# A change to a kernel

A Trainium2 kernel in Tile. Each change is traced through the code before it is run; then its result is given, and at the end why.

## The inputs

From the reference program:

~~~python
D_MODEL = 1024
BATCH = 1
SEQ = 1024
DEPTH = 2
MIX_WIDTH = D_MODEL
M_HEADS = 4
M_HEAD_DIM = (MIX_WIDTH // 2) // M_HEADS
M_WIDTH = M_HEADS * M_HEAD_DIM
A_HEADS = 8
A_HEAD_DIM = (MIX_WIDTH - M_WIDTH) // A_HEADS
A_WIDTH = A_HEADS * A_HEAD_DIM
D_FF = 4 * D_MODEL
CONV_WIDTH = 5
M_CHUNK = 64
DILATED_PATTERNS = ((128, 1), (512, 4), (2048, 16))
BAND_BLOCK = 64
ROPE_THETA = 10000.0
NORM_EPS = 1e-6
NEG_INF = -1e30
IN_SPLITS = (M_WIDTH, M_WIDTH, M_WIDTH, M_WIDTH, 2 * M_HEADS, 2 * M_HEADS, A_WIDTH, A_WIDTH, A_WIDTH)
IN_WIDTH = 4 * M_WIDTH + 4 * M_HEADS + 3 * A_WIDTH
kernel_name = "hybrid_mlstm_dilated_attn_encoder"
_drawn_inputs = setup_inputs
def setup_inputs(seed: int = 0) -> dict:
    key = jax.random.key(seed)
    ks = jax.random.split(key, 13)
    f32 = jnp.float32
    nrm = lambda k, shape: jax.random.normal(k, shape, f32)
    x = nrm(ks[0], (BATCH, SEQ, D_MODEL))
    norm1_g = 1.0 + 0.02 * nrm(ks[1], (DEPTH, D_MODEL))
    w_in = nrm(ks[2], (DEPTH, D_MODEL, IN_WIDTH)) * D_MODEL ** -0.5
    conv_w = nrm(ks[3], (DEPTH, CONV_WIDTH, 2 * M_WIDTH)) * CONV_WIDTH ** -0.5
    gate_i_b = 0.1 * nrm(ks[4], (DEPTH, 2 * M_HEADS))
    gate_f_b = (jnp.tile(jnp.linspace(3.0, 6.0, M_HEADS, dtype=f32), 2)[None, :]
                + 0.1 * nrm(ks[5], (DEPTH, 2 * M_HEADS)))
    head_norm_g = 1.0 + 0.02 * nrm(ks[6], (DEPTH, M_WIDTH))
    w_out = nrm(ks[7], (DEPTH, MIX_WIDTH, D_MODEL)) * MIX_WIDTH ** -0.5
    norm2_g = 1.0 + 0.02 * nrm(ks[8], (DEPTH, D_MODEL))
    w_up = nrm(ks[9], (DEPTH, D_MODEL, D_FF)) * D_MODEL ** -0.5
    w_down = nrm(ks[10], (DEPTH, D_FF, D_MODEL)) * D_FF ** -0.5
    final_g = 1.0 + 0.02 * nrm(ks[11], (D_MODEL,))
    return {"x": x, "norm1_g": norm1_g, "w_in": w_in, "conv_w": conv_w,
            "gate_i_b": gate_i_b, "gate_f_b": gate_f_b, "head_norm_g": head_norm_g,
            "w_out": w_out, "norm2_g": norm2_g, "w_up": w_up, "w_down": w_down,
            "final_g": final_g}
def setup_inputs(seed=0):
    import zlib
    import numpy as np
    out = dict(_drawn_inputs(seed))
    spreads = {}
    factors = {'norm1_g': 3.377,
     'gate_i_b': 25.262,
     'head_norm_g': 5.574,
     'final_g': 8.077,
     'norm2_g': 3.002}
    for name, (base, spread) in spreads.items():
        noise = np.random.default_rng([zlib.crc32(name.encode()), seed]).standard_normal(out[name].shape)
        drawn = base * np.exp(spread * noise) if base else spread * noise
        out[name] = __import__('jax').numpy.asarray(drawn.astype(out[name].dtype))
    for name, factor in factors.items():
        out[name] = (out[name] * factor).astype(out[name].dtype)
    return out
~~~

## The kernel

This version passes the check below. Parts that the changes do not touch are left out, as marked.

~~~python
import math
from contextlib import contextmanager
import numpy as np
import concourse.bacc as bacc
import concourse.bass as bass
import concourse.tile as tile
from concourse import mybir
from concourse.bass_utils import run_bass_kernel_spmd
from concourse.masks import make_identity
F32 = mybir.dt.float32
F32R = mybir.dt.float32r
AF = mybir.ActivationFunctionType
ALU = mybir.AluOpType
AX = mybir.AxisListType
PSUM = bass.MemoryType.PSUM
P = 128
D = 1024
S = 1024
KD = D // P
HALF = 512
DEPTH = 2
MH = 4
AH = 8
FF = 4096
NFF = FF // P
FCH = 8
NCH = NFF // FCH
POS = 1
NC = S // P
EPS = 1e-6
NEG = -1e30
KSCALE = 1.0 / math.sqrt(128.0)
def bc(ap, shape):
    return ap.to_broadcast(shape)
class Trunk:
    def __init__(self, tc, a, out):
        self.tc = tc
        self.nc = tc.nc
        self.a = a
        self.out = out
    def order(self, pool, tags):
        for tag, w, bufs in tags:
            pool.tile([P, w], F32, name=f"{tag}_", tag=tag, bufs=bufs)
    def tables(self, after):
        with self.tc.issue_after(after.ins):
            self.nc.scalar.preload_act_table_set("natural_log_exp_and_others")
    def ya(self, name, shape=(P, S), dt=F32):
        pool, tag = self.pools[self.L % 2]
        return pool.tile(list(shape), dt, name=name, tag=tag, bufs=KD)
    def yb(self, name, shape=(P, S), dt=F32):
        pool, tag = self.pools[1 - self.L % 2]
        return pool.tile(list(shape), dt, name=name, tag=tag, bufs=KD)
    def wload(self, src):
        raw = self.wp.tile([P, 4, P], F32, name="wr", tag="wr", bufs=3)
        self.nc.sync.dma_start(raw, src)
        return self.wsplit(raw)
    def wsplit(self, raw):
        nc = self.nc
        with self.tc.high_priority(400):
            wh = self.wp.tile([P, 4, P], F32R, name="wh", tag="wh", bufs=3)
            nc.scalar.copy(wh, raw)
            wl = self.wp.tile([P, 4, P], F32R, name="wl", tag="wl", bufs=3)
            nc.gpsimd.tensor_tensor(out=wl, in0=raw, in1=wh.bitcast(F32), op=ALU.subtract)
        return wh, wl
    def mm3(self, ps, w, j, xhl, t, start, stop):
        wh, wl = w
        xh, xl = xhl
        sl = slice(t * HALF, (t + 1) * HALF)
        nc = self.nc
        nc.tensor.matmul(ps, wh[:, j, :], xh[:, sl], start=start, stop=False)
        nc.tensor.matmul(ps, wh[:, j, :], xl[:, sl], start=False, stop=False)
        nc.tensor.matmul(ps, wl[:, j, :], xh[:, sl], start=False, stop=stop)
    def pj2(self):
        return [self.pj.tile([P, HALF], F32, name="pj", tag="pj", bufs=3) for _ in range(2)]
    def sumsq(self, acc, x, t, first, eng=None):
        nc = self.nc
        sl = slice(t * HALF, (t + 1) * HALF)
        if first:
            nc.scalar.activation(acc[:, sl], x, AF.Square)
        else:
            sq = self.nrm.tile([P, HALF], F32, name="sq", tag="sq", bufs=2)
            nc.scalar.activation(sq, x, AF.Square)
            (eng or (nc.gpsimd, nc.vector)[t]).tensor_tensor(out=acc[:, sl], in0=acc[:, sl], in1=sq, op=ALU.add)
    def rsqrt(self, r, src, v, tmp, scale=1.0, bias=0.0, fast=False):
        nc = self.nc
        nc.scalar.activation(r, src, AF.Ln, scale=scale, bias=bias)
        nc.scalar.activation(r, r, AF.Exp, scale=-0.5)
        if fast:
            nc.vector.tensor_scalar(out=v, in0=src, scalar1=scale, scalar2=EPS, op0=ALU.mult, op1=ALU.add)
        elif v is not src:
            nc.scalar.activation(v, src, AF.Identity, scale=scale, bias=bias)
        nc.vector.scalar_tensor_tensor(out=tmp, in0=r, scalar=-0.5, in1=r, op0=ALU.mult, op1=ALU.mult)
        nc.vector.tensor_tensor(out=tmp, in0=tmp, in1=v, op=ALU.mult)
        nc.vector.scalar_tensor_tensor(out=r, in0=tmp, scalar=1.5, in1=r, op0=ALU.add, op1=ALU.mult)
    def rms_part(self, r, acc, a, b, more=(), fast=False):
        nc = self.nc
        ps = self.pj.tile([P, HALF], F32, name="pj", tag="pj", bufs=3)[:, 0:b - a]
        sums = [acc[:, a:b], *more]
        for i, x in enumerate(sums):
            nc.tensor.matmul(ps, self.ones, x, start=i == 0, stop=i == len(sums) - 1)
        v, tmp = [self.nrm.tile([P, HALF], F32, name="sq", tag="sq", bufs=2)[:, 0:b - a] for _ in range(2)]
        self.rsqrt(r[:, a:b], ps, v, tmp, 1.0 / D, self.eps, fast)
    def rms(self, acc):
        nc = self.nc
        r = self.nrm.tile([P, S], F32, name="r", tag="r", bufs=2)
        for t in range(2):
            self.rms_part(r, acc, t * HALF, (t + 1) * HALF)
        return r
    def norm(self, xT, g, order, L):
        nc = self.nc
        acc = self.nrm.tile([P, S], F32, name="acc", tag="r", bufs=2)
        hs = [None] * KD
        ins = []
        def squares(d):
            for t in range(2):
                self.sumsq(acc, xT[d][:, t * HALF:(t + 1) * HALF], t, d == order[0],
                           nc.vector if L == 0 and d >= 3 else None)
        for d in order:
            hi = self.hlp.tile([P, S], F32R, name="hh", tag="hh", bufs=KD)
            lo = self.yb("hl", dt=F32R)
            cuts = (0, S) if L == 0 and d > 0 else (0, HALF, S)
            for a, b in zip(cuts, cuts[1:]):
                ins.append(nc.scalar.activation(hi[:, a:b], xT[d][:, a:b], AF.Copy, scale=g[:, d:d + 1]).ins)
                nc.vector.scalar_tensor_tensor(out=lo[:, a:b], in0=xT[d][:, a:b], scalar=g[:, d:d + 1],
                                               in1=hi[:, a:b].bitcast(F32), op0=ALU.mult, op1=ALU.subtract)
            hs[d] = hi, lo
            if L > 0:
# ... lines 128 to 133 left out
    def evac_r(self, out, ps, r, t):
        with self.tc.high_priority(400):
            self.nc.vector.tensor_tensor(out=out, in0=ps, in1=r[:, t * HALF:(t + 1) * HALF], op=ALU.mult)
    def proj(self, L, n, hs):
        ps = self.pj2()
        for i in range(2):
            w = self.wload(self.a["w_in"][L, n, :, 4 * i:4 * i + 4])
            for t in range(2):
                for j in range(4):
                    k = 4 * i + j
                    self.mm3(ps[t], w, j, hs[k], t, k == 0, k == KD - 1)
        return ps
    def gates(self, L, hs, acc, pl, order):
        nc = self.nc
        n_ = [0]
        def T():
            n_[0] += 1
            tag, bufs = (("G", 7),)[0]
            return pl.tile([P, S], F32, name=f"g{n_[0]}", tag=tag, bufs=bufs)
        ps = [self.mx.tile([P, HALF], F32, name="ps", tag="s", bufs=2) for _ in range(2)]
# ... lines 154 to 166 left out
        for t_, base, col, val in ((rsF, 1.0, 0, 0.0), (rsB, 1.0, P - 1, 0.0),
                                   (ngF, 0.0, 0, NEG), (ngB, 0.0, P - 1, NEG)):
            nc.gpsimd.memset(t_, base)
            nc.gpsimd.memset(t_[:, col::P], val)
        z = T()
        for t in range(2):
# ... lines 173 to 175 left out
        nc.scalar.activation(y, z, AF.Abs)
        nc.scalar.activation(y, y, AF.Exp, scale=-1.0)
        nc.vector.tensor_scalar(out=u, in0=y, scalar1=1.0, scalar2=None, op0=ALU.add)
        nc.scalar.activation(lf, u, AF.Ln)
        nc.vector.scalar_tensor_tensor(out=lf, in0=z, scalar=0.0, in1=lf, op0=ALU.min, op1=ALU.subtract)
        nc.vector.scalar_tensor_tensor(out=u, in0=u, scalar=-1.0, in1=y, op0=ALU.add, op1=ALU.subtract)
        nc.vector.tensor_tensor(out=lf, in0=lf, in1=u, op=ALU.add)
# ... lines 183 to 185 left out
        nc.scalar.activation(lfF, lfa, AF.Copy, scale=mF)
        nc.scalar.activation(lfB, lfa, AF.Copy, scale=mB)
# ... lines 188 to 194 left out
        MF, MB = y, u
# ... lines 196 to 198 left out
        MT = self.ya("MT")
        nc.scalar.activation(MB, MB, AF.Copy, scale=mB)
        nc.vector.scalar_tensor_tensor(out=MT, in0=MF, scalar=mF, in1=MB, op0=ALU.mult, op1=ALU.add)
        def tiny(w=NC):
            n_[0] += 1
            return pl.tile([P, w], F32, name=f"t{n_[0]}", tag=f"t{n_[0]}")
# ... lines 205 to 229 left out
        nc.scalar.activation(fl, fl, AF.Exp, scale=-1.0)
        nat = self.gnat.tile([P, 3, NC, 8], F32, name="nat", tag="nat", bufs=1)
        for i, src in enumerate((e, w, fl)):
            pt = self.mx.tile([P, NC, 32], F32, name="pt", tag="s", bufs=2)
# ... lines 234 to 237 left out
    def m_proj(self, L, h, hs, r, mp):
        nc = self.nc
        base = 1 + 4 * h
        so = mp.tile([P, S], F32, name="so", tag=f"so{h % 2}", bufs=1)
# ... lines 242 to 245 left out
        for i in range(2):
            ps = self.proj(L, base + 1 + i, hs)
            z = mp.tile([P, S + 4], F32, name="z", tag="z", bufs=3)
# ... lines 249 to 252 left out
            c = mp.tile([P, S], F32, name="c", tag="qk", bufs=4)
# ... lines 254 to 260 left out
        for c, eng in zip(qk[::-1], (nc.vector, nc.gpsimd)):
            sg = mp.tile([P, S + 4], F32, name="sg", tag="z", bufs=3)
# ... lines 263 to 272 left out
        zv = mp.tile([P, S + 4], F32, name="zv", tag="z", bufs=3)
        for t in range(2):
            self.evac_r(zv[:, t * HALF:(t + 1) * HALF], ps[t], r, t)
        v1 = mp.tile([P, NC, P + 1], F32, name="v1", tag=f"v1{h % 2}", bufs=1)
        nc.gpsimd.memset(v1[:, :, P:P + 1], 1.0)
        for g in range(2):
            pt = self.mx.tile([P, 4, P], F32, name="pt", tag="s", bufs=2)
# ... lines 280 to 283 left out
    def m_head(self, L, h, prj, gt, mp):
# ... lines 285 to 287 left out
        G = lambda nm, shape: mp.tile(shape, F32, name=nm, tag="G", bufs=7)
        E, qi, dec = [], [], []
        for d in range(2):
# ... lines 291 to 300 left out
            dc = mp.tile([P, NC], F32, name="dec", tag="dec", bufs=4)
# ... lines 302 to 307 left out
        for g in range(2):
            pt = self.mx.tile([P, 4, P], F32, name="pt", tag="s", bufs=2)
# ... lines 310 to 312 left out
        for g in range(2):
            pt = self.mx.tile([P, 4, P], F32, name="pt", tag="s", bufs=2)
# ... lines 315 to 320 left out
        H = [G("H", [P, NC, P + 2])[:, :, 0:P + 1] for d in range(2)]
        C = [None, None]
        pn = [None, None]
        for i in range(NC):
            for d in range(2):
                row = d * MH + h
                c = i if d == 0 else NC - 1 - i
                if i % 3 == 0:
                    pn[d] = self.mx.tile([P, 3, P + 1], F32, name="pn", tag="o", bufs=2)
# ... lines 330 to 337 left out
                if i < NC - 1:
                    wv = mp.tile([P, P + 1], F32, name="wv", tag="wv", bufs=3)
                    nc.scalar.activation(wv, v1[:, c], AF.Copy, scale=nat[:, 1, c, row:row + 1])
                    pk = self.mx.tile([P, P + 1], F32, name="pk", tag="t", bufs=1)
                    nc.tensor.matmul(pk, kn[:, c], wv, start=True, stop=True)
                    Cn = mp.tile([P, P + 1], F32, name="C", tag=f"C{d}", bufs=2)
                    if i == 0:
# ... lines 345 to 350 left out
    def m_tail(self, L, h, prj, gt, H, mp):
        nc = self.nc
        so, nat = prj[2], gt[2]
        for d in range(2):
            row = d * MH + h
            den = mp.tile([P, NC], F32, name="den", tag="den", bufs=2)
# ... lines 357 to 359 left out
            nc.vector.reciprocal(den, den)
            (nc.vector, nc.gpsimd)[d].tensor_tensor(out=H[d][:, :, 0:P], in0=H[d][:, :, 0:P],
                                                    in1=den.unsqueeze(2).to_broadcast([P, NC, P]), op=ALU.mult)
        hsum = H[0][:, :, 0:P]
        nc.vector.tensor_tensor(out=hsum, in0=hsum, in1=H[1][:, :, 0:P], op=ALU.add)
        sq = H[1][:, :, 0:P]
        nc.scalar.activation(sq, hsum, AF.Square)
        v, rr, tmp = [mp.tile([P, NC], F32, name=f"v{i}", tag=f"v{i}", bufs=2) for i in range(3)]
        nc.vector.tensor_reduce(out=v, in_=sq, axis=AX.X, op=ALU.add)
        nc.vector.tensor_scalar(out=v, in0=v, scalar1=1.0 / P, scalar2=EPS, op0=ALU.mult, op1=ALU.add)
        self.rsqrt(rr, v, v, tmp)
        nc.vector.tensor_tensor(out=hsum, in0=hsum, in1=rr.unsqueeze(2).to_broadcast([P, NC, P]), op=ALU.mult)
        y = self.ytile(h)
        for g in range(2):
            pt = self.mx.tile([P, 4, P], F32, name="pt", tag="s", bufs=2)
            for c in range(4):
                nc.tensor.transpose(pt[:, c], hsum[:, 4 * g + c], self.ident)
            sl = slice(g * HALF, (g + 1) * HALF)
            nc.vector.scalar_tensor_tensor(out=y[g], in0=pt.rearrange("p c t -> p (c t)"),
                                           scalar=self.hg[:, L, h:h + 1], in1=so[:, sl],
                                           op0=ALU.mult, op1=ALU.mult)
    def ytile(self, k):
        if k % 2 == 0:
            for t in range(2):
                self.Y[k // 4][t].append(self.ya("y", (P, 2, HALF)))
        return [self.Y[k // 4][t][k % 4 // 2][:, k % 2] for t in range(2)]
    def rope(self, ps, tabs, dst, pool, tag, bufs):
        nc = self.nc
        swap = [(i + 16) % 32 for i in range(32)]
        for t in range(2):
            c = pool.tile([P, HALF], F32, name="rc", tag=tag, bufs=bufs)
            s = pool.tile([P, HALF], F32, name="rs", tag=tag, bufs=bufs)
            with self.tc.high_priority(400):
                nc.vector.tensor_tensor(out=c, in0=ps[t], in1=tabs[0][t], op=ALU.mult)
                nc.vector.stream_shuffle(out=s, in_=ps[t], mask=swap)
            nc.gpsimd.tensor_tensor(out=s, in0=s, in1=tabs[1][t], op=ALU.mult)
            o, view = dst(t)
            nc.vector.tensor_tensor(out=o, in0=view(c), in1=view(s), op=ALU.add)
    @contextmanager
    def in_order(self):
        traced = self.nc.cur_bb.bb.instructions
        start = len(traced)
        yield
        last = None
        for ins in traced[start:]:
            if ins.engine == mybir.EngineType.PE:
                if last is not None:
                    self.tc.add_manual_dep(ins, last.name, mybir.DependencyInfo(
                        mybir.DependencyClass.NoSync, mybir.DependencyReason.DATA), reason="in_order")
                last = ins
    def a_proj(self, L, n, hs, ps):
        ps += self.pj2()
        for i in range(2):
            w = self.wload(self.a["w_in"][L, n, :, 4 * i:4 * i + 4])
            for t in range(2):
                for j in range(4):
                    k = 4 * i + j
                    self.mm3(ps[t], w, j, hs[k], t, k == 0, k == KD - 1)
                    if k < KD - 1 or t == 0:
                        yield
    def a_kq(self, L, p, hs, tabs, kk, qq, pool, tag, bufs):
        base = 1 + 4 * MH + 3 * p
        ps = []
        yield from self.a_proj(L, base, hs, ps)
        same = lambda x: x
# ... lines 425 to 427 left out
        yield from self.a_proj(L, base + 1, hs, ps)
        q4 = qq.rearrange("p (T r i) -> p T i r", T=NC, r=4)
        nat = lambda x: x.rearrange("p (T i r) -> p T i r", T=4, r=4)
        self.rope(ps, tabs, lambda t: (q4[:, 4 * t:4 * t + 4], nat), pool, tag, bufs)
        yield
    def a_v(self, r, ap, ps):
        nc = self.nc
        W = S + P
        vt = ap.tile([P, W], F32, name="vt", tag="p230", bufs=1)
        nc.gpsimd.memset(vt[:, 0:64], 0.0)
        nc.gpsimd.memset(vt[:, S + 64:W], 0.0)
        for t in range(2):
            self.evac_r(vt[:, 64 + t * HALF:64 + (t + 1) * HALF], ps[t], r, t)
        return vt
    def a_qkv(self, L, p, hs, r, tabs, ap, res):
        res += [ap.tile([P, S], F32, name=n, tag=f"{n}{p % 2}", bufs=1) for n in ("qq", "kk")]
        yield from self.a_kq(L, p, hs, tabs, res[1], res[0], ap, "rp", 2)
        ps = []
        yield from self.a_proj(L, 3 + 4 * MH + 3 * p, hs, ps)
        res.append(self.a_v(r, ap, ps))
        yield
    def a_split(self, qkv, ops):
        nc = self.nc
        qq, kk = qkv[:2]
        ks, qd, ql = ops
        for h in range(2):
            a, b = [slice(64 * x, 64 * x + 64) for x in (h, 1 - h)]
            hi = ks[h][a, 64:64 + S]
            nc.scalar.copy(hi, kk[a])
            nc.vector.tensor_tensor(out=ks[h][b, 64:64 + S], in0=kk[a], in1=hi.bitcast(F32), op=ALU.subtract)
            nc.scalar.copy(qd[h][a], qq[a])
            nc.gpsimd.tensor_tensor(out=ql[a], in0=qq[a], in1=qd[h][a].bitcast(F32), op=ALU.subtract)
            nc.scalar.copy(qd[h][b], qq[a])
    def a_scores(self, qkv, ops, pss, T):
        nc = self.nc
        qq, kk = qkv[:2]
        ks, qd, ql = ops
        own = [slice(64 * h, 64 * h + 64) for h in range(2)]
        q = slice(T * P, (T + 1) * P)
        k = slice(T * P, T * P + 256)
        for h in range(2):
            a = own[h]
            nc.tensor.matmul(pss[h][:, 1], qd[h][:, q], ks[h][:, k], start=True, stop=False)
            nc.tensor.matmul(pss[h][:, 1], ql[a, q], ks[h][a, k], start=False, stop=True)
        for h in range(2):
            a = own[h]
            for r in range(4):
                g = slice(32 * r, 32 * r + 32)
                nc.tensor.matmul(pss[h][g, 0], qq[a, T * P + 32 * r:T * P + 32 * r + 32], kk[a, r::4],
                                 start=True, stop=True)
    def a_vt(self, vt, ap, fill):
        nc = self.nc
        v1 = ap.tile([P, NC + 1, P], F32, name="v1", tag="v1", bufs=1)
        v23 = ap.tile([P, 8, P], F32, name="v23", tag="v23", bufs=1)
        jobs = [(v1, i, vt[:, i * P:(i + 1) * P]) for i in range(NC + 1)]
        jobs += [(v23, 2 * rr + jt, vt[:, 64 + 512 * jt + rr:64 + 512 * (jt + 1):4]) for rr in range(4) for jt in range(2)]
        for lo, n in ((0, 4), (4, 4), (8, 1), (9, 4), (13, 4)):
            pt = self.mx.tile([P, 4, P], F32, name="pt", tag="t", bufs=2)
            for i in range(n):
                nc.tensor.transpose(pt[:, i], jobs[lo + i][2], self.ident)
            dst, j = jobs[lo][0], jobs[lo][1]
            nc.scalar.copy(dst[:, j:j + n], pt[:, :n])
            fill(1)
        return v1, v23
    def a_pair(self, p, qkv, ops, ap, more, nxt=None):
# ... lines 493 to 495 left out
        def fill(n):
            for _ in range(n):
                next(more, None)
        def take1(T, o1, p1s):
            for b in range(2):
                for g in range(4):
                    gp = slice(32 * g, 32 * g + 32)
                    nc.tensor.matmul(o1[gp, T % 4], v1[:, T + b, gp], p1s[g // 2][:, b], start=b == 0, stop=b == 1)
            if T % 4 == 3:
                yv = y[T // 4].rearrange("p (T i r) -> p T r i", T=4, r=4)
                ov = o1.rearrange("p T (r i) -> p T r i", r=4)
                for i in range(4):
                    nc.scalar.copy(yv[:, i], ov[:, i])
        if p == 0:
            fill(2)
            v1, v23 = self.a_vt(qkv[2], ap, fill)
        for T in range(NC):
            pss = [self.mx.tile([P, 2, 256], F32, name="ps", tag="s", bufs=2) for _ in range(2)]
            self.a_scores(qkv, ops, pss, T)
            if T == 0:
                if p > 0:
                    v1, v23 = self.a_vt(qkv[2], ap, fill)
                p23 = [ap.tile([P, 2, 4, NC, 32], F32, name=f"p23{h}", tag=f"p23{h}", bufs=1) for h in range(2)]
            sms = []
            for h in range(2):
                sm = ap.tile([P, 2, 256], F32, name="sm", tag="sm", bufs=2)
                nm, l = [ap.tile([P, 1], F32, name=n_, tag=n_, bufs=2) for n_ in ("nm", "l")]
                b0 = 32 * (NC - 1 - T)
                a0 = 480 + 256 * (2 if T == 0 else 0 if T == NC - 1 else 1)
                mk = self.am[:, b0:b0 + 2 * (a0 - b0)].rearrange("p (g w) -> p g w", g=2)[:, :, 0:256]
                nc.vector.tensor_tensor_reduce(out=sm, in0=pss[h], in1=mk, op0=ALU.add, op1=ALU.min, scale=-0.125,
                                               scalar=3e38, accum_out=nm)
                nc.scalar.activation(sm, sm, AF.Exp, scale=-1.0, bias=nm, accum_out=l)
                nc.vector.reciprocal(l, l)
                nc.vector.tensor_scalar(out=sm, in0=sm, scalar1=l, scalar2=None, op0=ALU.mult)
                sms.append(sm)
            if late:
                take1(*late)
            fill(5 if T < NC - 1 else 3)
            if T % 4 == 0:
                o1 = self.mx.tile([P, 4, P], F32, name="o1", tag="o", bufs=1)
            p1s = []
            for h in range(2):
                pt = self.mx.tile([P, 4, P], F32, name="pt", tag="t", bufs=2)
                smf = sms[h].rearrange("p g w -> p (g w)")
                for i in range(4):
                    nc.tensor.transpose(pt[:, i], smf[:, i * P:(i + 1) * P], self.ident)
                p1 = ap.tile([P, 2, P], F32, name="p1", tag="p1", bufs=2)
                nc.scalar.copy(p1, pt[:, 2:4])
                nc.vector.tensor_copy(p23[h][:, :, :, T], pt[:, 0:2].rearrange("p j (r i) -> p j r i", r=4))
                p1s.append(p1)
            late = T, o1, p1s
        if nxt and POS == 0:
            self.a_split(nxt, ops)
        fill(1)
        take1(*late)
        if nxt and POS == 1:
            self.a_split(nxt, ops)
        fill(3)
        for g in range(2):
            o2 = self.mx.tile([P, 2, 256], F32, name="o2", tag="o", bufs=1)
            for rr in range(2):
                r = 2 * g + rr
                for jt in range(2):
                    for g4 in range(4):
                        gp = slice(32 * g4, 32 * g4 + 32)
                        nc.tensor.matmul(o2[gp, rr], v23[:, 2 * r + jt, gp],
                                         p23[g4 // 2][:, jt, r].rearrange("p T i -> p (T i)"),
                                         start=jt == 0, stop=jt == 1)
# ... lines 565 to 567 left out
            if nxt and POS == 2 + g:
                self.a_split(nxt, ops)
            fill(3 if g == 0 else 48)
    def layer(self, L, xT):
# ... lines 572 to 575 left out
        if L > 0:
            for d in range(KD):
                nc.gpsimd.dma_start(self.xd[:, d], xT[d])
        self.Y = [[[], []], [[], []]]
        with tc.tile_pool(name=f"mx{L}", bufs=1, space=PSUM, reuse_waits="tile") as self.mx:
            with tc.tile_pool(name=f"mp{L}", bufs=1, reuse_waits="tile") as mp:
# ... lines 582 to 585 left out
                for h in range(MH):
# ... lines 587 to 589 left out
                    if h == MH - 1:
                        cos = self.nrm.tile([P, S], F32, name="cos", tag="r", bufs=2)
                        tabs = [[cos[:, t * HALF:(t + 1) * HALF] for t in range(2)],
                                [self.nrm.tile([P, HALF], F32, name="sin", tag="sq", bufs=2) for _ in range(2)]]
                        for i in range(2):
                            for t in range(2):
                                sl = slice(t * HALF, (t + 1) * HALF)
                                nc.gpsimd.dma_start(tabs[i][t], a["rope"][:, i, sl])
                                nc.gpsimd.tensor_tensor(out=tabs[i][t], in0=tabs[i][t], in1=r[:, sl], op=ALU.mult)
                    pend = (L, h, prj, gt, self.m_head(L, h, prj, gt, mp), mp)
                qkv, ps = [self.ya(n) for n in ("qq", "kk")], []
                for _ in self.a_kq(L, 0, hs, tabs, qkv[1], qkv[0], mp, "z", 3):
                    pass
                more = self.a_proj(L, 3 + 4 * MH, hs, ps)
                for _ in range(8):
                    next(more)
                self.m_tail(*pend)
                for _ in more:
                    pass
        with tc.tile_pool(name=f"ax{L}", bufs=1, space=PSUM, reuse_waits="tile") as self.mx:
            with tc.tile_pool(name=f"ap{L}", bufs=1, reuse_waits="tile") as ap:
                self.order(ap, (("p230", 2 * S, 1), ("rp", HALF, 2), ("qq1", S, 1), ("kk1", S, 1)))
                ks = [ap.tile([P, S + P], F32R, name="ks", tag=f"ks{h}") for h in range(2)]
                qd = [ap.tile([P, S], F32R, name="qd", tag=f"qd{h}") for h in range(2)]
                ops = ks, qd, ap.tile([P, S], F32R, name="ql", tag="ql")
                for x in ks:
                    for o in (0, S + 64):
                        nc.scalar.activation(x[:, o:o + 64], self.ident[:, 0:64], AF.Copy, scale=0.0)
                self.a_split(qkv, ops)
                self.am = ap.tile([P, 1760], F32, name="am", tag="am")
                nc.gpsimd.dma_start(self.am, a["am"])
                qkv.append(self.a_v(r, ap, ps))
                with self.in_order():
                    for p in range(AH // 2 - 1):
                        nxt = []
                        self.a_pair(p, qkv, ops, ap, self.a_qkv(L, p + 1, hs, r, tabs, ap, nxt), nxt)
                        qkv = nxt
                self.a_pair(AH // 2 - 1, qkv, ops, ap, iter(()))
        with tc.tile_pool(name=f"up{L}", bufs=1, reuse_waits="tile") as self.up:
            self.order(self.up, (("u2", HALF, 4), ("wb", HALF, 4)))
            x2 = [self.yb("x2") for _ in range(KD)]
            for o in range(KD):
                nc.gpsimd.dma_start(x2[o], (a["x"] if L == 0 else self.xd)[:, o])
            early = self.out_early(L, x2)
            with tc.tile_pool(name=f"dn{L}", bufs=1, space=PSUM, reuse_waits="tile") as self.dn:
# ... lines 635 to 639 left out
    def parts(self, src):
        nc = self.nc
        hi, lo = [self.hlp.tile([P, 2, HALF], F32R, name="b", tag="hh", bufs=KD) for _ in range(2)]
        nc.scalar.copy(hi, src)
        nc.vector.tensor_tensor(out=lo, in0=src, in1=hi.bitcast(F32), op=ALU.subtract)
        return hi, lo
    def operand(self, b):
        return [self.parts(x) for x in b]
    def tsum(self, T, a, b, op):
        for j in range(2):
            self.nc.vector.tensor_tensor(out=T[j], in0=a[j], in1=b[j], op=op)
        return self.operand(T)
    def fetch(self, tag, src, m, h):
        if tag == "wa":
            w = [self.wp.tile([P, 4, P], F32, name="wr", tag="wr", bufs=3) for _ in range(3)]
            w.append(self.up.tile([P, 4, P], F32, name="wa", tag="wa"))
        else:
            w = [self.up.tile([P, 4, P], F32, name=tag, tag=tag, bufs=4) for _ in range(4)]
        for q in range(4):
            self.nc.sync.dma_start(w[q], src(q, m, h))
        return w
    def wsum(self, w, out, a, b, op):
        for q in range(4):
            (self.nc.gpsimd, self.nc.vector)[q % 2].tensor_tensor(out=w[out][q], in0=w[a][q], in1=w[b][q], op=op)
    def products(self, ws, parts):
        nc = self.nc
        res = []
        for w in ws:
            self.turn = (self.turn + 1) % 8
            if self.turn < 3 or self.dn is None:
                ps = self.pj.tile([P, HALF], F32, name="pj", tag="pj", bufs=3)
            else:
                ps = self.dn.tile([P, HALF], F32, name="ph", tag="ph", bufs=5)
            wh, wl = self.wsplit(w)
            for k in range(4):
                hi, lo = [x[:, k % 2] for x in parts[k // 2]]
                nc.tensor.matmul(ps, wh[:, k, :], hi, start=k == 0, stop=False)
                nc.tensor.matmul(ps, wh[:, k, :], lo, start=False, stop=False)
                nc.tensor.matmul(ps, wl[:, k, :], hi, start=False, stop=k == 3)
            res.append(ps)
        return res
    def add(self, out, a, b):
        self.nc.vector.tensor_tensor(out=out, in0=a, in1=b, op=ALU.add)
    def seven(self, src, B, op, take, nxt, early=None, end=None):
        near, far = self.sides
        self.sides = far, near
        w = {(0, 0): self.fetch("wa", src, 0, 0)}
        if early:
            w[1, 0], T = early
        else:
            w[1, 0] = self.fetch(near, src, 1, 0)
            T = [self.up.tile([P, 2, HALF], F32, name="T", tag="T", bufs=2) for _ in range(2)]
        w[1, 1] = self.fetch(far, src, 1, 1)
        (B11, B12), (B21, B22) = B
        if not early:
            ps = self.products(w[0, 0], op)
        self.wsum(w, (1, 0), (0, 0), (1, 0), ALU.subtract)
        op = self.tsum(T, B22, B12, ALU.subtract)
        if not early:
            take(1, ps)
        ps = self.products(w[1, 0], op)
        self.wsum(w, (1, 0), (1, 1), (1, 0), ALU.subtract)
        op = self.tsum(T, T, B11, ALU.add)
        take(7, ps)
        ps = self.products(w[1, 0], op)
        op = self.tsum(T, B21, T, ALU.subtract)
        if not early:
            self.wsum(w, (0, 0), (1, 0), (0, 0), ALU.add)
# ... lines 708 to 710 left out
        if not early:
            op = self.tsum(T, B12, B11, ALU.subtract)
            take(4, ps)
            ps = self.products(w[0, 0], op)
        op = self.operand(B21)
        take(4 if early else 5, ps)
        ps = self.products(w[0, 1], op)
        self.wsum(w, (1, 0), (0, 1), (1, 0), ALU.subtract)
        op = self.operand(B22)
        take(2, ps)
# ... lines 721 to 726 left out
    def into(self, x2, fin, early=False):
        u2 = [self.up.tile([P, HALF], F32, name="u2", tag="u2", bufs=4) for _ in range(4)]
        u3 = []
        X = lambda m, t, q: x2[2 * q + m][:, t * HALF:(t + 1) * HALF]
        ends = {4: (1, 0), 2: (0, 0), 3: (0, 1), 6 if early else 5: (1, 1)}
        def take(n, ps):
            if n == 7:
                u3.extend(self.up.tile([P, HALF], F32, name="u3", tag="u3", bufs=4) for _ in range(4))
# ... lines 735 to 757 left out
    def out_early(self, L, x2):
# ... lines 759 to 761 left out
        T = [self.nrm.tile([P, 2, HALF], F32, name="T", tag="r", bufs=2) for _ in range(2)]
        acc, seen = [], [0, 0]
        def fin(o, t):
            if not acc:
                acc.append(self.nrm.tile([P, S], F32, name="acc", tag="r", bufs=2))
                self.B = [[[self.ya("B", (P, 2, HALF)) for _ in range(2)] for _ in range(2)] for _ in range(2)]
            x = x2[o][:, t * HALF:(t + 1) * HALF]
            nc.scalar.activation(self.B[o // 4][t][o % 4 // 2][:, o % 2], x, AF.Copy, scale=self.g2[:, L, o:o + 1])
            self.sumsq(acc[0], x, t, seen[t] == 0, nc.vector)
            seen[t] += 1
        take = self.into(x2, fin, True)
        (B11, B12), _ = self.Y
        op = self.operand(B11)
        ps = []
        for q in range(4):
            w = self.wp.tile([P, 4, P], F32, name="wr", tag="wr", bufs=3)
            nc.sync.dma_start(w, src(q, 0, 0))
            ps += self.products([w], op)
        op = self.tsum(T, B12, B11, ALU.subtract)
        take(1, ps)
        A21 = self.fetch("wb", src, 1, 0)
        ps = []
        for q in range(4):
            w = self.wp.tile([P, 4, P], F32, name="wr", tag="wr", bufs=3)
            nc.sync.dma_start(w, src(q, 1, 1))
            nc.gpsimd.tensor_tensor(out=w, in0=A21[q], in1=w, op=ALU.add)
            ps += self.products([w], op)
        take(5, ps)
        return src, take, (A21, T), acc
    def out_proj(self, early):
        src, take, rest, acc = early
        op = self.seven(src, self.Y, None, take, lambda: None, rest)
        return acc[0], self.operand(self.B[0][0])
    def up_proj(self, L, c, acc, op):
        nc = self.nc
        u = [[[self.up.tile([P, 2, HALF], F32, name="u", tag="u", bufs=8) for _ in range(2)] for _ in range(2)]
             for _ in range(2)]
        C = lambda m, t, q: u[m][t][q // 2][:, q % 2]
        def out(m, t):
            for x in u[m][t]:
                r = self.r2[:, t * HALF:(t + 1) * HALF].unsqueeze(1).to_broadcast([P, 2, HALF])
                nc.vector.scalar_tensor_tensor(out=x, in0=x, scalar=0.0, in1=r, op0=ALU.max, op1=ALU.mult)
                nc.scalar.activation(x, x, AF.Square)
# ... lines 805 to 826 left out
    def down_proj(self, L, c, x2, u, op):
        last = c + 1 == NCH
        fin, end = self.final(x2) if last and L == DEPTH - 1 else (None, None)
        return self.seven(lambda q, m, h: self.a["w_down"][L, 2 * c + h, 2 * q + m], u, op, self.into(x2, fin),
                          lambda: None if last else self.operand(self.B[0][0]), end=end)
    def final(self, x2):
        nc = self.nc
        acc, r = [self.nrm.tile([P, S], F32, name=n, tag="r", bufs=2) for n in ("acc", "r")]
        jobs = []
        def part(o, a, b, first, last):
            x = x2[o][:, a:b]
            sq = acc[:, a:b] if first else self.up.tile([P, HALF], F32, name="sq", tag="u2", bufs=4)[:, 0:b - a]
            nc.scalar.activation(sq, x, AF.Square)
            if o in (1, 3, 5):
                nc.scalar.activation(x, x, AF.Copy, scale=self.gf[:, o:o + 1])
            if last:
                jobs.append((a, b, [sq]))
            elif not first:
                nc.vector.tensor_tensor(out=acc[:, a:b], in0=acc[:, a:b], in1=sq, op=ALU.add)
        def rms(fast=False):
            self.rms_part(r, acc, *jobs[-1], fast)
        def scale():
            a, b, _ = jobs.pop(0)
            for o in range(KD):
                x = x2[o][:, a:b]
                if o in (1, 3, 5):
                    nc.gpsimd.tensor_tensor(out=x, in0=x, in1=r[:, a:b], op=ALU.mult)
                else:
                    nc.vector.scalar_tensor_tensor(out=x, in0=x, scalar=self.gf[:, o:o + 1], in1=r[:, a:b],
                                                   op0=ALU.mult, op1=ALU.mult)
                nc.sync.dma_start(self.out[:, o, a:b], x)
        def fin(o, t):
            part(o, t * HALF, (t + 1) * HALF, o == 1, (o, t) == (KD - 2, 0))
        def end(w, parts):
            ws = []
            for q in range(4):
                if q < 2:
                    s = self.up.tile([P, 2, 4, P], F32R, name="s", tag="T", bufs=2)
                    wh, wl = s[:, 0], s[:, 1]
                else:
                    wh, wl = [self.up.tile([P, 4, P], F32R, name="s", tag="u3", bufs=4) for _ in range(2)]
                nc.scalar.copy(wh, w[q])
                nc.gpsimd.tensor_tensor(out=wl, in0=w[q], in1=wh.bitcast(F32), op=ALU.subtract)
                ws.append((wh, wl))
            n = HALF // 2
            for z in range(2):
                ps = []
                for q in range(4):
                    i = 4 * z + q
                    ps.append((self.pj.tile([P, HALF], F32, name="pj", tag="pj", bufs=3) if i % 8 < 3 else
                               self.dn.tile([P, HALF], F32, name="ph", tag="ph", bufs=5))[:, 0:n])
                    for k in range(4):
                        hi, lo = [x[:, k % 2, z * n:(z + 1) * n] for x in parts[k // 2]]
                        nc.tensor.matmul(ps[q], ws[q][0][:, k], hi, start=k == 0, stop=False)
                        nc.tensor.matmul(ps[q], ws[q][0][:, k], lo, start=False, stop=False)
                        nc.tensor.matmul(ps[q], ws[q][1][:, k], hi, start=False, stop=k == 3)
                    if q == z + 1:
                        rms()
                for q in range(4):
                    a = HALF + z * n
                    self.add(x2[2 * q][:, a:a + n], ps[q], x2[2 * q][:, a:a + n])
                    part(2 * q, a, a + n, False, q == 3)
                if z == 1:
                    rms(True)
                scale()
            scale()
        return fin, end
    def run(self):
        tc, nc, a = self.tc, self.nc, self.a
        nc.scalar.preload_act_table_set("natural_log_exp_and_others")
        with tc.tile_pool(name="cst", bufs=1) as cp, tc.tile_pool(name="wp", bufs=1) as self.wp, \
                tc.tile_pool(name="hl", bufs=1) as self.hlp, tc.tile_pool(name="yx", bufs=1) as yxp, \
                tc.tile_pool(name="nrm", bufs=1) as self.nrm, tc.tile_pool(name="gnat", bufs=1) as self.gnat, \
                tc.tile_pool(name="pj", bufs=1, space=PSUM) as self.pj:
            self.L, self.pools = 0, ((yxp, "yx"), (self.hlp, "hl"))
            def const(nm, shape, eng=nc.sync):
                t = cp.tile(shape, F32, name=nm, tag=nm)
                eng.dma_start(t, a[nm])
                return t
            self.g1 = const("g1", [P, DEPTH, KD], nc.gpsimd)
            self.ws0, xT = [], []
            for d in range(KD):
                xT.append(self.ya("x"))
                for t in range(2 if d == 0 else 1):
                    sl = slice(t * HALF, (t + 1) * HALF if d == 0 else S)
                    nc.sync.dma_start(xT[d][:, sl], a["x"][:, d, sl])
                    if d == 0 and t == 0 or d == 2:
                        self.ws0.append(self.wload(a["w_in"][0, 0, :, 2 * d:2 * d + 4]))
            self.gb = const("gb", [P, DEPTH])
            self.cw = const("cw", [P, DEPTH, 2 * MH, 5])
# ... lines 917 to 921 left out
            self.ident = cp.tile([P, P], F32, name="ident", tag="ident")
            make_identity(nc, self.ident)
            self.ones = cp.tile([P, P], F32, name="ones", tag="ones")
            nc.vector.memset(self.ones, 1.0)
            self.eps = cp.tile([P, 1], F32, name="eps", tag="eps")
# ... lines 927 to 930 left out
def constants():
    p = np.arange(P)
    t = np.arange(S, dtype=np.float32)
    inv = (np.float32(10000.0) ** (-np.arange(32, dtype=np.float32) / np.float32(32))).astype(np.float32)
    dim = 16 * ((p // 32) % 2) + p % 16
    ang = t[None, :] * inv[dim][:, None]
    sgn = np.where(p % 32 < 16, -1.0, 1.0).astype(np.float32)
    rope = np.stack([np.cos(ang), np.sin(ang) * sgn[:, None]], 1).astype(np.float32)
    s_, t_ = np.arange(P)[:, None], np.arange(P)[None, :]
    cm = np.stack([np.where(s_ <= t_, 0.0, -NEG), np.where(s_ >= t_, 0.0, -NEG)], 1).astype(np.float32)
    i, r = p % 32, p // 32
    am = np.zeros((P, 1760), np.float32)
    dj = np.arange(480)[None, :] - 224 - i[:, None]
    cnt = (np.abs(dj) <= 64).astype(int) + (dj % 4 == 0)
    am[:, 0:480] = np.where(cnt == 0, 8 * NEG, np.where(cnt == 2, 8 * math.log(2.0), 0.0))
    w = np.arange(256)[None, :]
    band = np.abs(w - 64 - (4 * i + r)[:, None]) <= 64
    for v, ok in enumerate((w < 192, w >= 0, w >= 64)):
        am[:, 480 + 256 * v:736 + 256 * v] = np.where(band & ok, 0.0, 8 * NEG)
    dirm = np.stack([(p % 8 < 4), (p % 8 >= 4)], 1).astype(np.float32)
    return {"rope": rope, "cm": cm, "am": am, "dirm": dirm}
def w_in_columns():
    mq, mk, mv, mo, mi, mf = 0, 512, 1024, 1536, 2048, 2056
    aq, ak, av = 2064, 2576, 3088
    c = np.arange(P)
    cols = [mi + c % 16]
    for h in range(MH):
        cols += [b + h * P + c for b in (mo, mq, mk, mv)]
    quad, row = c // 32, c % 32
    rot = (quad // 2) * 64 + (row // 16) * 32 + (quad % 2) * 16 + row % 16
    for p in range(AH // 2):
        cols += [ak + p * P + rot, aq + p * P + rot, av + p * P + c]
    return cols
def arrange(inputs):
    f = {k: np.asarray(v) for k, v in inputs.items()}
    cat = np.concatenate
    w_in = f["w_in"][:, :, cat(w_in_columns())]
    kpc = lambda w: w.reshape(DEPTH, -1, P, w.shape[2] // P, P)
    ch = lambda g: g.reshape(g.shape[0], -1, P).transpose(2, 0, 1)
    bias = cat([f["gate_i_b"], f["gate_f_b"]], 1)
    o = {
        "x": f["x"][0].T.reshape(KD, P, S).transpose(1, 0, 2),
        "g1": ch(f["norm1_g"]), "g2": ch(f["norm2_g"]), "hg": ch(f["head_norm_g"]),
        "gf": f["final_g"].reshape(KD, P).T,
        "gb": bias[:, np.arange(P) % 16].T,
        "cw": f["conv_w"].reshape(DEPTH, 5, 2 * MH, P).transpose(3, 0, 2, 1),
        "w_in": kpc(w_in).transpose(0, 3, 2, 1, 4),
# ... lines 978 to 981 left out
    o.update(constants())
    return {k: np.ascontiguousarray(v) for k, v in o.items()}
def kernel(**inputs):
    arrays = arrange(inputs)
    nc = bacc.Bacc("TRN2", target_bir_lowering=False, num_devices=1)
    a = {k: nc.dram_tensor(k, v.shape, mybir.dt.from_np(v.dtype), kind="ExternalInput").ap()
         for k, v in arrays.items()}
    out = nc.dram_tensor("out", (P, KD, S), F32, kind="ExternalOutput").ap()
    with tile.TileContext(nc) as tc:
        Trunk(tc, a, out).run()
    res = run_bass_kernel_spmd(nc, [arrays], core_ids=[0])
    o = np.asarray(res.results[0]["out"])
    return np.ascontiguousarray(o.transpose(1, 0, 2).reshape(D, S).T)[None]
~~~

## The check

Each version is built for the chip and then run in the instruction-level simulator with its race detector on. The run must end, and the outputs must be finite and agree with the reference within bounds. A version can fail by a data race, a semaphore race, a deadlock, NaN or inf, wrong values, a read of memory that it has not written, or a refusal by the build. The simulator fills memory that was never written with NaN and refuses most reads of bytes that still belong to an earlier tile. Tile gives a tile its slot at its first write; tiles of one tag take their slots in the order in which the code first writes them, while other ready work may be reordered; a deadlock over slots is found when the kernel is built.

## Change 1, to the kernel above

~~~diff
--- before.py
+++ after.py
@@ -51,7 +51,7 @@
         pool, tag = self.pools[1 - self.L % 2]
         return pool.tile(list(shape), dt, name=name, tag=tag, bufs=KD)
     def wload(self, src):
-        raw = self.wp.tile([P, 4, P], F32, name="wr", tag="wr", bufs=3)
+        raw = self.wp.tile([P, 4, P], F32, name="wr", tag="wr", bufs=2)
         self.nc.sync.dma_start(raw, src)
         return self.wsplit(raw)
     def wsplit(self, raw):
@@ -456,7 +456,7 @@
             nc.scalar.copy(hi, kk[a])
             nc.vector.tensor_tensor(out=ks[h][b, 64:64 + S], in0=kk[a], in1=hi.bitcast(F32), op=ALU.subtract)
             nc.scalar.copy(qd[h][a], qq[a])
-            nc.gpsimd.tensor_tensor(out=ql[a], in0=qq[a], in1=qd[h][a].bitcast(F32), op=ALU.subtract)
+            nc.gpsimd.tensor_tensor(out=ql[h][a], in0=qq[a], in1=qd[h][a].bitcast(F32), op=ALU.subtract)
             nc.scalar.copy(qd[h][b], qq[a])
     def a_scores(self, qkv, ops, pss, T):
         nc = self.nc
@@ -466,9 +466,8 @@
         q = slice(T * P, (T + 1) * P)
         k = slice(T * P, T * P + 256)
         for h in range(2):
-            a = own[h]
             nc.tensor.matmul(pss[h][:, 1], qd[h][:, q], ks[h][:, k], start=True, stop=False)
-            nc.tensor.matmul(pss[h][:, 1], ql[a, q], ks[h][a, k], start=False, stop=True)
+            nc.tensor.matmul(pss[h][:, 1], ql[h][:, q], ks[h][:, k], start=False, stop=True)
         for h in range(2):
             a = own[h]
             for r in range(4):
@@ -522,7 +521,8 @@
                 nm, l = [ap.tile([P, 1], F32, name=n_, tag=n_, bufs=2) for n_ in ("nm", "l")]
                 b0 = 32 * (NC - 1 - T)
                 a0 = 480 + 256 * (2 if T == 0 else 0 if T == NC - 1 else 1)
-                mk = self.am[:, b0:b0 + 2 * (a0 - b0)].rearrange("p (g w) -> p g w", g=2)[:, :, 0:256]
+                x = self.am[:, b0:b0 + 256]
+                mk = bass.AP(x.tensor, x.offset, [x.ap[0], (a0 - b0, 2), (1, 256)])
                 nc.vector.tensor_tensor_reduce(out=sm, in0=pss[h], in1=mk, op0=ALU.add, op1=ALU.min, scale=-0.125,
                                                scalar=3e38, accum_out=nm)
                 nc.scalar.activation(sm, sm, AF.Exp, scale=-1.0, bias=nm, accum_out=l)
@@ -611,12 +611,17 @@
                 self.order(ap, (("p230", 2 * S, 1), ("rp", HALF, 2), ("qq1", S, 1), ("kk1", S, 1)))
                 ks = [ap.tile([P, S + P], F32R, name="ks", tag=f"ks{h}") for h in range(2)]
                 qd = [ap.tile([P, S], F32R, name="qd", tag=f"qd{h}") for h in range(2)]
-                ops = ks, qd, ap.tile([P, S], F32R, name="ql", tag="ql")
+                ql = [ap.tile([P, S], F32R, name="ql", tag=f"ql{h}") for h in range(2)]
+                ops = ks, qd, ql
                 for x in ks:
                     for o in (0, S + 64):
                         nc.scalar.activation(x[:, o:o + 64], self.ident[:, 0:64], AF.Copy, scale=0.0)
+                for h in range(2):
+                    b = slice(64 * (1 - h), 64 * (1 - h) + 64)
+                    nc.scalar.activation(ql[h][b].rearrange("p (c t) -> p c t", t=P),
+                                         self.ident[b].unsqueeze(1).to_broadcast([64, NC, P]), AF.Copy, scale=0.0)
                 self.a_split(qkv, ops)
-                self.am = ap.tile([P, 1760], F32, name="am", tag="am")
+                self.am = ap.tile([P, 1248], F32, name="am", tag="am")
                 nc.gpsimd.dma_start(self.am, a["am"])
                 qkv.append(self.a_v(r, ap, ps))
                 with self.in_order():
@@ -651,7 +656,7 @@
         return self.operand(T)
     def fetch(self, tag, src, m, h):
         if tag == "wa":
-            w = [self.wp.tile([P, 4, P], F32, name="wr", tag="wr", bufs=3) for _ in range(3)]
+            w = [self.wp.tile([P, 4, P], F32, name="wr", tag="wr", bufs=2) for _ in range(3)]
             w.append(self.up.tile([P, 4, P], F32, name="wa", tag="wa"))
         else:
             w = [self.up.tile([P, 4, P], F32, name=tag, tag=tag, bufs=4) for _ in range(4)]
@@ -774,7 +779,7 @@
         op = self.operand(B11)
         ps = []
         for q in range(4):
-            w = self.wp.tile([P, 4, P], F32, name="wr", tag="wr", bufs=3)
+            w = self.wp.tile([P, 4, P], F32, name="wr", tag="wr", bufs=2)
             nc.sync.dma_start(w, src(q, 0, 0))
             ps += self.products([w], op)
         op = self.tsum(T, B12, B11, ALU.subtract)
@@ -782,7 +787,7 @@
         A21 = self.fetch("wb", src, 1, 0)
         ps = []
         for q in range(4):
-            w = self.wp.tile([P, 4, P], F32, name="wr", tag="wr", bufs=3)
+            w = self.wp.tile([P, 4, P], F32, name="wr", tag="wr", bufs=2)
             nc.sync.dma_start(w, src(q, 1, 1))
             nc.gpsimd.tensor_tensor(out=w, in0=A21[q], in1=w, op=ALU.add)
             ps += self.products([w], op)
@@ -939,7 +944,7 @@
     s_, t_ = np.arange(P)[:, None], np.arange(P)[None, :]
     cm = np.stack([np.where(s_ <= t_, 0.0, -NEG), np.where(s_ >= t_, 0.0, -NEG)], 1).astype(np.float32)
     i, r = p % 32, p // 32
-    am = np.zeros((P, 1760), np.float32)
+    am = np.zeros((P, 1248), np.float32)
     dj = np.arange(480)[None, :] - 224 - i[:, None]
     cnt = (np.abs(dj) <= 64).astype(int) + (dj % 4 == 0)
     am[:, 0:480] = np.where(cnt == 0, 8 * NEG, np.where(cnt == 2, 8 * math.log(2.0), 0.0))
~~~

### Trace

1. Hunks in order.
- `wload`: tag "wr" in pool `wp` goes from `bufs=3` to `bufs=2`.
- `a_split`: the low part of q is written to `ql[h][a]` instead of `ql[a]`.
- `a_scores`: the second matmul takes `ql[h][:, q]` and `ks[h][:, k]` on 128 partitions instead of 64.
- `a_pair`: `mk` becomes a hand-built `bass.AP` with dims (a0 - b0, 2), (1, 256) over `self.am`.
- `layer`: `ql` becomes two tiles, tags "ql0" and "ql1". Their other halves are filled by ScalarE Copy with scale 0.0. `am` shrinks from 1760 to 1248 columns.
- `fetch`, with "wa": three "wr" tiles at `bufs=2`, plus one "wa" tile from `up`.
- `out_early`: two allocations of "wr" at `bufs=2`.
- `constants`: `am` has 1248 columns.

2. `wload` with two slots. Each raw tile is written by `dma_start(raw, src)` and read by `nc.scalar.copy(wh, raw)` and the gpsimd subtraction, then by nothing else. Trip 1 takes slot 0 and trip 2 slot 1. Trip 3 waits for the two readers of trip 1. Those readers need "wh" and "wl" slots (3 each), which free as the matmuls finish. In `run`, `ws0` gets two loads (d = 0, t = 0, and d = 2), both split at once. No raw tile stays alive past its split, so two slots cost overlap only.

3. Do the ql halves get a full set of written bytes? For h = 0, a is 0:64 and b is 64:128. The fill writes `ql[0][b]`, and `a_split` writes `ql[0][a]`. For h = 1 the fill's b is 0:64 and `a_split` writes 64:128. Together all 128 partitions and 1024 columns are written before the first `a_scores`. The source `self.ident[b].unsqueeze(1).to_broadcast([64, NC, P])` is 64 x 8 x 128, and the output rearranged with t=P is 64 x 8 x 128. The identity is finite, so scale 0.0 yields zeros. Later splits for p = 1 to 3 write only the a half of the same tiles, leaving the zeros in place.

4. Is the matmul value unchanged? The stationary operand `ql[h][:, q]` is [128, 128] and the moving one `ks[h][:, k]` is [128, 256]. The b partitions of `ks[h]` hold the low part of k, and the pads at 0:64 and S+64:S+128 are zeroed on all partitions. These finite values meet zeros in `ql[h]`, so the product is ql times k-high on the a partitions, as before. The accumulation pair keeps start on the first and stop on the second, in the same 256 columns of one bank. Both operands are F32R and lie in SBUF.

5. Mask bounds. At T = 0: b0 = 224, a0 = 480 + 512 = 992, step 768; the second block covers 992:1248, which ends exactly at the tile. At T = 3: b0 = 128, a0 = 736, step 608, so 128:384 and 736:992. At T = 7: b0 = 0, a0 = 480, so 0:256 and 480:736. The old width of 1760 came from 224 + 2 * 768, needed only for the rearrange. `constants` fills 480 + 3 * 256 = 1248 columns, and the DRAM tensor takes its shape from the array, so `dma_start(self.am, a["am"])` matches. The partition dim is `x.ap[0]`, with one row per step, and the later dims stay inside the row, as the Trainium skill's SBUF page requires. The AP keeps `x.tensor`, so the access remains on the am tile.

6. Space. `ap` gains 4096 bytes per partition for the second ql and loses 512 * 4 = 2048 for `am`. `wp` loses one 4 * 128 * 4 = 2048-byte slot. The sum while `ap` is open is therefore +4096 - 2048 - 2048 = 0 bytes, and the other phases only shrink. Capacity does not grow anywhere.

7. `out_early`. Each trip of its loops allocates one "wr" tile, DMAs it, possibly adds `A21[q]` into it on gpsimd, and calls `self.products([w], op)`, which splits it. Nothing reads w after that. A21 is in tag "wb" with four slots. Trip q = 2 waits for the split of q = 0, which does not depend on q = 2. This works with two slots.

8. `fetch` with "wa". The list is w[0], w[1], w[2] in "wr" and w[3] in "wa". First writes are the DMAs in `for q in range(4)`: q = 0 takes slot 0 and q = 1 takes slot 1. The DMA for q = 2 needs a slot, so w[0] must be released, meaning every access to w[0] must have finished. Who accesses w[0] last?

9. `down_proj` calls `self.seven(...)` without `early`, so every `if not early` branch runs. On `w[0, 0]` the printed accesses are: `ps = self.products(w[0, 0], op)` (all q); `self.wsum(w, (1, 0), (0, 0), (1, 0), ALU.subtract)`, reading it; `self.wsum(w, (0, 0), (1, 0), (0, 0), ALU.add)`, writing it; and then a second `ps = self.products(w[0, 0], op)` after the T sum. The tile w[0] is therefore still accessed by the second `products`, through `wsplit`.

10. Could reordering let those late accesses to w[0] run before w[2] is loaded? `products` in its first call goes through q = 0, 1, 2, 3, and each trip runs `wh = self.wp.tile(... tag="wh", bufs=3)` with `nc.scalar.copy(wh, raw)` as first write. First writes within a tag keep code order. The first call's q = 2 copy reads w[2], so it needs w[2]'s DMA. The second call's q = 0 copy, reading w[0], is a later "wh" tile and must follow it. The chain is:
- DMA into w[2] waits for the release of w[0];
- the release of w[0] waits for the second `products` copy of w[0];
- that copy waits, by tag order of "wh", for the first `products` copy of w[2];
- that copy waits for the DMA into w[2].

The chain closes on itself. `high_priority(400)` changes priority, not the order of first writes in a tag. Moving the `near` and `far` DMAs ahead of w[2]'s does not break it, since none of the four links uses them.

11. With three slots, w[0], w[1] and w[2] each had their own and w[3] sat in "wa", so the chain lacked its first link. This also explains the 3 + 1 split in `fetch`.

12. The early call from `out_proj`. There w[0, 0][0] is read by the first `wsum` at q = 0, and the printed lines give no later read of it. Lines 708 to 710 and 721 to 726 are left out, so this call is not decided here. It does not matter: `down_proj` on every chunk takes the non-early branch, and its deciding lines are printed.

13. Weighing. The attention edits hold up: zero halves filled, mask bounds exact, space neutral. The "wr" reduction leaves `fetch` asking for three simultaneously live tiles from two slots, on every non-early call of `seven`, with a wait cycle no schedule avoids. It should be found while slots are assigned at build, before any value is computed. The forecast is a deadlock over the "wr" slots.

Verdict before the run: it deadlocks (chance of passing: 2 in 100).

### Result

The version deadlocked.

~~~text
DeadlockException: Deadlock detected!
Tile rs_11620 (needed by I-11624, InstMemset from kernel.py::169) is waiting for a slot of tag 'hl' of pool 'hl' (bufs=8); all of that tag's slots are held by x2_5368, x2_5369, x2_5370, x2_5371, x2_5372, x2_5373, x2_5374, x2_5375.
Tile wa_6812 (needed by I-6816, InstDMACopy from kernel.py::664) is waiting for a slot of tag 'wa' (without tag= or offset=, a tile's tag is its name) of pool 'up0' (bufs=1); all of that tag's slots are held by wa_6141.
Tile wr_6140 (needed by I-6144, InstDMACopy from kernel.py::664) is waiting for a slot of tag 'wr' (without tag= or offset=, a tile's tag is its name) of pool 'wp' (bufs=2); all of that tag's slots are held by wr_6138, wr_6139.
Tile wc_6827 (needed by I-6831, InstDMACopy from kernel.py::664) is waiting for a slot of tag 'wc' (without tag= or offset=, a tile's tag is its name) of pool 'up0' (bufs=4); all of that tag's slots are held by wc_6146, wc_6147, wc_6148, wc_6149.
Tile wb_6519 (needed by I-6523, InstDMACopy from kernel.py::664) is waiting for a slot of tag 'wb' (without tag= or offset=, a tile's tag is its name) of pool 'up0' (bufs=4); all of that tag's slots are held by wb_6156, wb_6157, wb_6158, wb_6159.
Tile b_6328 (needed by I-6330, InstTensorCopy from kernel.py::648) is waiting for a slot of tag 'hh' of pool 'hl' (bufs=8); all of that tag's slots are held by b_6122, b_6123, b_6126, b_6127, b_6238, b_6239, b_6242, b_6243.
If the tiles on a line above must be live at the same time, raise bufs= for their tag or give some of them another tag.
  line 995, in kernel: with tile.TileContext(nc) as tc:
~~~

## Trying a fix

Step 10 found it: wr_6140, from `fetch`, is w[2], while wr_6138 and wr_6139, w[0] and w[1], hold both "wr" slots and wa_6141 is w[3]. A repair must give all four tiles slots; `up` can lend the missing one without enlarging `wp` during attention.

~~~diff
--- before.py
+++ after.py
@@ -657,6 +657,6 @@
     def fetch(self, tag, src, m, h):
         if tag == "wa":
-            w = [self.wp.tile([P, 4, P], F32, name="wr", tag="wr", bufs=2) for _ in range(3)]
-            w.append(self.up.tile([P, 4, P], F32, name="wa", tag="wa"))
+            w = [self.wp.tile([P, 4, P], F32, name="wr", tag="wr", bufs=2) for _ in range(2)]
+            w += [self.up.tile([P, 4, P], F32, name="wa", tag="wa", bufs=2) for _ in range(2)]
         else:
             w = [self.up.tile([P, 4, P], F32, name=tag, tag=tag, bufs=4) for _ in range(4)]
~~~

The four tiles of `w[0, 0]` now have two "wr" and two "wa" slots, so the DMA into w[2] no longer waits for w[0]. `up` grows by 2048 bytes per partition, exactly what `wp` gave up, and attention keeps its neutral total. The remaining risks are the shifted placement in `up`, a slot wait in left-out lines, and the attention edits, whose values the deadlock kept from being checked. Chance of passing: 87 in 100.

The patched version passed the check.

The run confirms the cause: with two "wr" and two "wa" slots the build finishes and the values agree, though the patched version was not run on a chip. The patch cures the fault for the check and adds no ordering. It gives up the space saved while `up` is open, where the 2048 bytes return; the attention part of the change stays whole. Going back to `bufs=3` for "wr" would give the four tiles their slots too, but in `wp`, which is also open during attention, so the 2048 bytes would return there as well.

## Why change 1 failed

The case turns on two rules of Tile: tiles of one tag are first written in code order, as the check states, and a tile gives up its slot only after its last access. Here the second `products` reads w[0] again only after the first has used the whole group, so all four tiles need a slot each. Before the change, `bufs=3` on "wr" and the one "wa" tile gave `fetch` those four slots.

On a chip. The build stops while the instructions are being ordered, so no program exists and nothing reaches a chip.

The trace in hindsight. The forecast was right, and steps 8 to 10 decided it. Step 9 argued from `down_proj`. The stalled call is likely an earlier one without `early`, inside the left-out part of `up_proj`, but the same printed branches of `seven` apply. Step 12 left the early call open because of left-out lines. The patched version clears the doubts, as far as the check tests them, over `ql`, the mask's hand-built access pattern, the 1248 columns and the space, since the repair leaves those edits in place.

To carry over. When `bufs` of a shared tag is cut, check each helper that takes several tiles of that tag as one group: count the tiles whose last access, read or write, has to wait until the last tile of the group is written. The tag needs a slot for each of those and one for that last tile.
